# A change to a kernel

A Trainium2 kernel in raw Bass. Each change is traced through the code before it is run; then its result is given, and at the end why.

## The inputs

From the reference program:

~~~python
D_MODEL = 1024
BATCH = 1
SEQ = 256
DEPTH = 2
CHUNK = 64
Q_BLOCK = 128
ROPE_THETA = 500000.0
NORM_EPS = 1e-6
NEG_INF = -1e30
N_EVEN = (DEPTH + 1) // 2
N_ODD = DEPTH // 2
H_A = 8
Q_LORA = 256
KV_LORA = 128
NOPE_A = 64
ROPE_A = 32
V_A = 64
H_B = 8
DH_B = 64
ROT_B = DH_B // 4
H_IDX = 8
D_IDX = 32
ROT_IDX = D_IDX // 4
TOPK_MAX = 256
EVEN_SPLIT_SIZES = (Q_LORA, KV_LORA, ROPE_A, H_B * DH_B, H_B * DH_B, H_B * DH_B, H_IDX * D_IDX, D_IDX, H_IDX)
IN_EVEN = sum(EVEN_SPLIT_SIZES)
MIX_EVEN = H_A * V_A + H_B * DH_B
H_C = 8
DH_C = 64
ROT_C = DH_C // 4
IN_ODD = 3 * H_C * 2 * DH_C
MIX_ODD = H_C * 2 * DH_C
D_FF = 2816
N_EXP = 8
TOP_E = 2
D_FF_E = 3584
kernel_name = 'hybrid_mla_dsa_diffattn_moe_streaming'
_drawn_inputs = setup_inputs
def setup_inputs(seed: int = 0) -> dict:
    key = jax.random.key(seed)
    keys = jax.random.split(key, 32)
    kl = [keys[i] for i in range(32)]
    f32 = jnp.float32
    def w(i, shape, fan_in):
        return jax.random.normal(kl[i], shape, f32) * fan_in ** -0.5
    def gain(i, shape):
        return 1.0 + 0.02 * jax.random.normal(kl[i], shape, f32)
    E, O = N_EVEN, N_ODD
    return {
        'x': jax.random.normal(kl[0], (BATCH, SEQ, D_MODEL), f32),
        'ev_norm_mix': gain(1, (E, D_MODEL)),
        'ev_w_in': w(2, (E, D_MODEL, IN_EVEN), D_MODEL),
        'ev_g_q_lat': gain(3, (E, Q_LORA)),
        'ev_w_uq': w(4, (E, Q_LORA, H_A * (NOPE_A + ROPE_A)), Q_LORA),
        'ev_g_kv_lat': gain(5, (E, KV_LORA)),
        'ev_w_ukv': w(6, (E, KV_LORA, H_A * (NOPE_A + V_A)), KV_LORA),
        'ev_g_idx_k': gain(7, (E, D_IDX)),
        'ev_w_out': w(8, (E, MIX_EVEN, D_MODEL), MIX_EVEN),
        'ev_norm_ffn': gain(9, (E, D_MODEL)),
        'ev_w_gate': w(10, (E, D_MODEL, D_FF), D_MODEL),
        'ev_w_up': w(11, (E, D_MODEL, D_FF), D_MODEL),
        'ev_w_down': w(12, (E, D_FF, D_MODEL), D_FF),
        'od_norm_mix': gain(13, (O, D_MODEL)),
        'od_w_qkv': w(14, (O, D_MODEL, IN_ODD), D_MODEL),
        'od_lambda_q1': 0.1 * jax.random.normal(kl[15], (O, DH_C), f32),
        'od_lambda_k1': 0.1 * jax.random.normal(kl[16], (O, DH_C), f32),
        'od_lambda_q2': 0.1 * jax.random.normal(kl[17], (O, DH_C), f32),
        'od_lambda_k2': 0.1 * jax.random.normal(kl[18], (O, DH_C), f32),
        'od_g_sub': gain(19, (O, 2 * DH_C)),
        'od_w_out': w(20, (O, MIX_ODD, D_MODEL), MIX_ODD),
        'od_norm_ffn': gain(21, (O, D_MODEL)),
        'od_w_router': w(22, (O, D_MODEL, N_EXP), D_MODEL),
        'od_w_gate_e': w(23, (O, N_EXP, D_MODEL, D_FF_E), D_MODEL),
        'od_w_up_e': w(24, (O, N_EXP, D_MODEL, D_FF_E), D_MODEL),
        'od_w_down_e': w(25, (O, N_EXP, D_FF_E, D_MODEL), D_FF_E),
        'final_norm': gain(26, (D_MODEL,)),
    }
def setup_inputs(seed=0):
    import zlib
    import numpy as np
    out = dict(_drawn_inputs(seed))
    spreads = {}
    factors = {'ev_g_q_lat': 3.838,
     'od_norm_mix': 2.691,
     'final_norm': 22.131,
     'od_lambda_k1': 3.233,
     'od_lambda_k2': 5.143,
     'od_g_sub': 3.308,
     'od_norm_ffn': 3.071}
    for name, (base, spread) in spreads.items():
        noise = np.random.default_rng([zlib.crc32(name.encode()), seed]).standard_normal(out[name].shape)
        drawn = base * np.exp(spread * noise) if base else spread * noise
        out[name] = __import__('jax').numpy.asarray(drawn.astype(out[name].dtype))
    for name, factor in factors.items():
        out[name] = (out[name] * factor).astype(out[name].dtype)
    return out
~~~

## The kernel

This version passes the check below. Parts that the changes do not touch are left out, as marked.

~~~python
import math
from contextlib import ExitStack
import concourse.bass as bass
from concourse import mybir
ALU = mybir.AluOpType
ACT = mybir.ActivationFunctionType
AX = mybir.AxisListType
F32 = mybir.dt.float32
F32R = mybir.dt.float32r
I32 = mybir.dt.int32
U32 = mybir.dt.uint32
P = 128
S, D = 256, 1024
T = S // P
KC = D // P
# ... lines 16 to 20 left out
NOPE, ROPE_A, V_A = 64, 32, 64
DH = 64
Q_LORA, KV_LORA = 256, 128
D_IDX = 32
D_FF, D_FF_E, N_EXP = 2816, 3584, 8
# ... lines 26 to 32 left out
RAW, HL = 7, 3
# ... lines 34 to 37 left out
FFN_STEPS = 6
T_QKV = T_FFN + 33
T_OUT1 = T_QKV + 12
T_MOE = T_OUT1 + 4
AHEAD = 3
E_STEPS = D_FF_E // 512
JOB = 6 * E_STEPS
CAP = 96
MAX_OVER = 5
COLS = N_EXP + MAX_OVER
SLOTS = COLS * CAP + 1
EMPTY = COLS * CAP
LAST = N_EXP - 1
# ... lines 51 to 53 left out
assert JOB % RAW == 0 and JOB % HL == 0 and E_STEPS % 2 == 1
# ... lines 55 to 58 left out
def ffn_tiles(n):
    if n == 0:
        return [0, 1], [2, 3], []
    if n < FFN_STEPS - 1:
        b = 4 + 6 * (n - 1)
        return [b, b + 1], [b + 2, b + 3], [b + 4, b + 5]
    if n == FFN_STEPS - 1:
# ... lines 66 to 72 stand in the diff
        return [], [], [(n - 1, [b, b + 1])]
    down = [(n - 2, [b + 4, b + 5]), (n - 1, [b + 6, b + 7])] if n and n % 2 == 0 else []
    return [b, b + 1], [b + 2, b + 3], down
def trunk(nc, a):
    x_in, consts_in, rope_in, out = a["x"], a["consts"], a["rope"], a["out"]
    with ExitStack() as ctx:
        base = 16512
        limit = 229368
        def at(name, offset, shape, dt=F32):
            return nc.alloc_sbuf_tensor_at(name, shape, dt, offset=offset).ap()
# ... lines 83 to 97 left out
        xt_hi, xt_at = sb("xt_hi", [P, KC, S], F32R)
        xt_lo, _ = sb("xt_lo", [P, KC, S], F32R)
        z, z_at = sb("z", [P, T, ZW])
        qa, qa_at = sb("qa", [P, T, H, NOPE + ROPE_A])
        ka, ka_at = sb("ka", [P, T, H, NOPE + ROPE_A])
        qk_t, qk_at = sb("qk_t", [P, 2, KC, S])
# ... lines 104 to 120 left out
        xn = at("xn", z_at + 16384, [P, T, D])
# ... lines 122 to 130 left out
        oc_hi = at("oc_hi", qa_at, [P, 4, S], F32R)
        oc_lo = at("oc_lo", qa_at + 4096, [P, 4, S], F32R)
        last_hi = at("last_hi", z_at + 16384, [P, 2, S], F32R)
        last_lo = at("last_lo", z_at + 18432, [P, 2, S], F32R)
        ht_hi = at("ht_hi", z_at + 8192, [P, 4, S], F32R)
# ... lines 136 to 143 stand in the diff
        y_hi = at("y_hi", qa_at, [CAP, 512], F32R)
        y_lo = at("y_lo", qa_at + 4096, [CAP, 512], F32R)
        sel = at("sel", qa_at + 8192, [P, T, CAP], F32R)
        sel_t = at("sel_t", qa_at + 9216, [CAP, S], F32R)
        ident_r = at("ident_r", qa_at + 10240, [P, P], F32R)
        y = at("y", qa_at, [CAP, D])
        y_got = at("y_got", qk_at, [P, 2 * T, D])
        gained = at("gained", xt_at + 8192, [P, T, 512])
        moe_s = at("moe_s", pr_at + 4928, [P, 240])
        top_i = at("top_i", pr_at + 4864, [P, T, 8], U32)
        over_s = at("over_s", sc_at + 1024, [P, 144])
        wr = at("wr", pr_at + 4096, [P, KC, N_EXP])
        wr_2 = at("wr_2", pr_at + 4352, [P, KC, 2 * N_EXP], F32R)
# ... lines 157 to 165 left out
        ones, _ = sb("ones", [P, P])
        ones_r, _ = sb("ones_r", [P, P], F32R)
        tri_r, _ = sb("tri_r", [P, P], F32R)
        iota_1, _ = sb("iota_1", [P, P])
        chose_r, _ = sb("chose_r", [P, T, 8], F32R)
        hidden = [cst[:, K_HID:K_HID + P], cst[:, K_HID + P:K_HID + P + S]]
        B = [nc.alloc_psum_tensor(f"bank{i}", [P, 512], F32).ap() for i in range(8)]
# ... lines 173 to 388 left out
        pick_0, tmp, spot = pair(48), pair(64), pair(96)
# ... lines 390 to 393 left out
        before = over_s[:, 0:8 * (MAX_OVER + 1)].rearrange("p (o e) -> p o e", e=8)
        picked = over_s[:, 48:80].rearrange("p (k b e) -> p k b e", k=2, b=T)
        @block.scalar
        def _(act):
            act.dma_start(gain_rows[G_MIX0:G_MIX0 + 8, :], a["ev_norm_mix"][0].rearrange("(c p) -> c p", p=P)).then_inc(mix_landed, 16)
            def hi_part(i, size=None):
# ... lines 400 to 403 left out
                act.activation(w_hi[:, i % HL, 0:size], raw[:, i % RAW, 0:size], ACT.Copy).then_inc(hi_ready, 1)
            def hi_piece(i, c):
# ... lines 406 to 409 left out
                part = act.activation(w_hi[:, i % HL, n * c:n * c + n], raw[:, i % RAW, n * c:n * c + n], ACT.Copy)
                if c == 3:
                    part.then_inc(hi_ready, 1)
# ... lines 413 to 421 left out
            def job_hi(j, i):
# ... lines 423 to 425 left out
                act.activation(w_hi[:, g % HL, :], raw[:, g % RAW, :], ACT.Copy).then_inc(hi_ready, 1)
# ... lines 427 to 439 left out
            def qkv_unit(k):
                c0 = QKV_COLS[k]
                act.wait_ge(tile_used, T_QKV + 2 * k + 2)
                act.activation(z[:, 0, c0:c0 + 512], B[2 * (k % 2)][:, :], ACT.Copy, scale=stat[:, 4:5]).then_inc(unit_out[11 + k], 1)
            def in_unit(q, b=0):
                c0, c1 = IN_COLS[q]
                act.wait_ge(tile_used, IN_TILES[q][1] + 1)
                act.activation(z[:, b, c0:c1], B[2 * (q % 2) + b][:, 0:c1 - c0], ACT.Copy, scale=stat[:, b:b + 1]).then_inc(unit_out[q], 1)
# ... lines 448 to 466 left out
            def first_quarters(c0):
                n = size_of[0] // 4
                for c in (c0, c0 + 1):
                    part = act.activation(w_hi[:, 0, n * c:n * c + n], raw[:, 0, n * c:n * c + n], ACT.Copy)
                    part.then_inc(hi_ready if c == 3 else first_hi, 1)
# ... lines 472 to 516 left out
            act.activation(q0[:, 0:512], B[6][:, 0:512], ACT.Copy, scale=stat[:, 8:9]).then_inc(unit_out[5], 1)
            act.activation(q0[:, 512:768], B[4][:, 0:256], ACT.Copy, scale=stat[:, 8:9]).then_inc(unit_out[6], 1)
            hi_part(7)
            act.wait_ge(tile_used, T_UKV + 1)
            for q in range(2):
# ... lines 522 to 524 left out
                act.activation(z[:, 0, V_MLA + 256 * q:V_MLA + 256 * q + 256].rearrange("p (h d) -> p h d", h=4),
                               src[:, :, NOPE:], ACT.Copy, scale=stat[:, 10:11]).then_inc(unit_out[7 + q], 1)
            hi_part(8)
            def turn(first, n, dst):
                for g in range(n):
                    if (first + g) % 2 == 0 or 10 <= first + g < 14:
                        act.wait_ge(turn_t, first + g + 1)
                        d, parts, width = dst(g)
                        act.activation(d, B[turn_bank(first + g)][0:parts, 0:width], ACT.Copy).then_inc(turn_s, 1)
# ... lines 534 to 588 left out
            def attend_odd(half, beside):
                for i in range(H + 2):
                    n = H * half + i
                    u = 4 * H + n
                    if i >= 2:
# ... lines 594 to 597 left out
                        act.activation(pt[:, v % 2].rearrange("p k q -> p (k q)")[:, 0:nk], B[6][:, 0:nk], ACT.Copy)\
# ... lines 599 to 618 left out
            act.activation(ones_r, ones, ACT.Copy).then_inc(wr_split, 1)
            act.activation(tri_r, tri, ACT.Copy).then_inc(wr_split, 1)
# ... lines 621 to 624 left out
            for n in range(FFN_STEPS + 1):
# ... lines 626 to 639 left out
                if d:
                    c = 4 if n < FFN_STEPS else 2
                    for b in range(T):
                        act.wait_ge(f_t, 2 * (n - 1) + b + 1)
                        dst, bank = ht_hi if n < FFN_STEPS else last_hi, B[f_bank(n - 1, b)]
                        act.activation(dst[:, 0:c, b * P:b * P + P], bank[:, 0:c * P].rearrange("p (c t) -> p c t", c=c),
                                       ACT.Copy).then_inc(f_thi, 1)
# ... lines 647 to 680 left out
            act.activation(stat[:, 95:96], ones[:, 0:1], ACT.Exp)
# ... lines 682 to 696 left out
            act.activation(ident_r, ident, ACT.Copy).then_inc(wr_split, 1)
            fill_o(1, 1, 1)
            act.wait_ge(wr_gained, 1)
            act.activation(wr_2[:, :, 0:N_EXP], wr[:, :, :], ACT.Copy).then_inc(wr_split, 1)
            def scale_rows(b):
                act.wait_ge(rows_gained, 1 + 2 * b)
                act.wait_ge(inv_ready, 8 + b)
                act.activation(xn[:, b], xn[:, b], ACT.Copy, scale=stat[:, 6 + b:7 + b]).then_inc(rows_scaled, 1)
# ... lines 705 to 707 left out
            def fill_plain(b, c0, n, bank):
                filled[1] += 1
                act.wait_ge(fill_t, filled[1])
                act.activation(xt_hi[:, c0:c0 + n, b * P:b * P + P], B[bank][:, 0:n * P].rearrange("p (c t) -> p c t", c=n), ACT.Copy)\
# ... lines 712 to 718 left out
            token_squares(6, [1])
            root(7, 1)
            scale_rows(1)
# ... lines 722 to 735 stand in the diff
                    g, u, d = job_tiles(n)
                    for i in g + u:
                        if i >= AHEAD:
                            job_hi(j, i)
                    if g:
                        act.wait_ge(tile_used, j * JOB + T_MOE + g[-1] + 1)
                        if n:
                            act.wait_ge(m_h, j * E_STEPS + n)
                        act.activation(sg[0:CAP, 0], B[0][0:CAP, :], ACT.Silu).then_inc(m_silu, 1)
                    for m, pair in d:
                        act.wait_ge(m_t, j * E_STEPS + m + 1)
                        act.activation(ht_hi[:, :, turned(m)], B[h_bank(m)][:, 0:4 * CAP].rearrange("p (c t) -> p c t", c=4), ACT.Copy)\
                           .then_inc(m_thi, 1)
                    for m, pair in d:
                        job_hi(j, pair[0])
                        if n == E_STEPS and not last:
                            take_next(j)
                        job_hi(j, pair[1])
                    if last and n == 1:
                        act.wait_ge(y_stored, j * 16 + 16)
                        act.activation(stat[:, 92:93], ones[:, 0:1], ACT.Copy).then_inc(rows_all_stored, 1)
                        act.wait_ge(gap_ready, 1)
                        act.activation(moe_s[:, 32:34], moe_s[:, 32:34], ACT.Exp).then_inc(gate_exp, 1)
                    if last and n == 4:
                        act.wait_ge(sel_turned, 1)
                        act.activation(sel_t[:, :], B[1][0:CAP, 0:S], ACT.Copy).then_inc(sel_t_ready, 1)
            def leave(j):
                act.wait_ge(y_stored, j * 16 + 16)
                for i in range(AHEAD):
                    if i:
                        act.wait_ge(tile_used, j * JOB + T_MOE + JOB - 2 + i)
                        act.activation(y[:, 512 * (i - 1):512 * i], B[4 + i][0:CAP, :], ACT.Copy).then_inc(y_out, 1)
# ... lines 768 to 772 left out
            with act.Fori(0, n_over + LAST) as j:
                job(j)
                leave(j)
            end = n_over + LAST
            job(end, last=True)
            act.activation(stat[:, 93:94], ones[:, 0:1], ACT.Sqrt)
            act.wait_ge(tile_used, end * JOB + T_MOE + JOB - 1)
            act.activation(y_hi[:, :], B[5][0:CAP, :], ACT.Copy).then_inc(y_hi_ready, 1)
            act.wait_ge(tile_used, end * JOB + T_MOE + JOB)
            act.activation(y[:, 512:], B[6][0:CAP, :], ACT.Copy).then_inc(y_hi_ready, 1)
# ... lines 783 to 792 left out
            for b in range(T):
                act.wait_ge(half_gained, b + 1)
                act.activation(x[:, b, 0:512], gained[:, b], ACT.Copy, scale=stat[:, LAST_MS + b:LAST_MS + b + 1])\
                   .then_inc(done_1 if b else done, 1)
        @block.gpsimd
        def _(pool):
            pool.memset(ones[:, :], 1.0).then_inc(ones_set, 1)
# ... lines 800 to 814 left out
            def rotate(qk, n):
# ... lines 816 to 826 left out
                pool.tensor_tensor(x1, x1, t2, ALU.subtract)
# ... lines 828 to 850 left out
            pool.tensor_tensor(wr[:, :, :], wr[:, :, :], gains[:, G_FFN1:G_FFN1 + KC].unsqueeze(2).to_broadcast([P, KC, N_EXP]), ALU.mult)\
                .then_inc(wr_gained, 1)
            pool.wait_ge(gain_row_landed, 16)
            for b, c0, n, added_so_far in ((0, 0, D, 7), (1, 0, 512, 7), (1, 512, 512, 9)):
                pool.wait_ge(x_added, added_so_far)
                pool.tensor_tensor(xn[:, b, c0:c0 + n], x[:, b, c0:c0 + n], gain_row[:, c0:c0 + n], ALU.mult).then_inc(rows_gained, 1)
# ... lines 857 to 863 left out
            link(pool.tensor_tensor(first_row[:, LAST:N_EXP], number[:, 7:8], first_row[:, LAST:N_EXP], ALU.add))
            pool.tensor_tensor(row_of, spot, first_row.unsqueeze(1).to_broadcast([P, T, N_EXP]), ALU.add)
            link(pool.tensor_tensor(rank, cum, ov, ALU.subtract))
            link(pool.tensor_scalar(moved, rank, float(CAP), float((LAST - 1) * CAP - 1), ALU.mult, ALU.add))
            link(pool.tensor_tensor(moved, moved, first_row, ALU.subtract))
            link(pool.tensor_scalar(picked[:, 0], spot, float(CAP), None, ALU.is_gt))
            link(pool.tensor_tensor(picked[:, 0], picked[:, 0], moved.unsqueeze(1).to_broadcast([P, T, N_EXP]), ALU.mult))
            link(pool.tensor_tensor(row_of, row_of, picked[:, 0], ALU.add))
            for k, one in enumerate((pick_0, tmp)):
                ins = pool.tensor_tensor(picked[:, k], one, row_of, ALU.mult)
# ... lines 874 to 882 left out
            link(pool.tensor_scalar(number[:, 0:MAX_OVER + 1], before[:, :, 0], float(LAST), None, ALU.min))
# ... lines 884 to 886 left out
            for b in range(T):
                for k in range(2):
                    pool.indirect_dma_start(slot_rows, bass.IndirectOffsetOnAxis(ap=rows[:, 2 * b + k:2 * b + k + 1], axis=0), xn[:, b], None)\
# ... lines 890 to 899 left out
        def _(dve):
# ... lines 901 to 905 left out
            def lo_part(i):
                size = size_of[i]
                dve.wait_ge(hi_ready, i + 1)
                dve.tensor_tensor(w_lo[:, i % HL, 0:size], raw[:, i % RAW, 0:size], w_hi[:, i % HL, 0:size].bitcast(F32),
                                  ALU.subtract).then_inc(lo_ready, 1)
            def lo_piece(i, c):
# ... lines 912 to 914 left out
                part = dve.tensor_tensor(w_lo[:, i % HL, n * c:n * c + n], raw[:, i % RAW, n * c:n * c + n],
                                         w_hi[:, i % HL, n * c:n * c + n].bitcast(F32), ALU.subtract)
                if c == 3:
                    part.then_inc(lo_ready, 1)
# ... lines 919 to 946 left out
            def fill(gain, banks):
                for g in banks:
# ... lines 949 to 951 left out
                    for c in mine:
                        scale = gains[:, gain(c):gain(c) + 1]
                        dve.scalar_tensor_tensor(xt_lo[:, c, :], B[4 + g][:, (c % 2) * S:(c % 2 + 1) * S], scale,
                                                 xt_hi[:, c, :].bitcast(F32), ALU.mult, ALU.subtract).then_inc(fill_lo, 1)
# ... lines 956 to 965 left out
            def fill_block(b, gain):
                for k in range(2):
                    counts["chunks"] += 4
                    dve.wait_ge(fill_hi, counts["chunks"])
                    for c in range(4 * k, 4 * k + 4):
                        dve.scalar_tensor_tensor(xt_lo[:, c, b * P:b * P + P], B[block_bank(b, k)][:, (c % 4) * P:(c % 4 + 1) * P],
                                                 gains[:, gain(c):gain(c) + 1], xt_hi[:, c, b * P:b * P + P].bitcast(F32),
                                                 ALU.mult, ALU.subtract).then_inc(fill_lo, 1)
            def fill_o(layer, half, b):
# ... lines 975 to 978 left out
                if layer:
                    dve.scalar_tensor_tensor(dst, src, gains[:, G_SUB:G_SUB + 1], hi, ALU.mult, ALU.subtract).then_inc(o_filled_lo, 1)
                else:
                    dve.tensor_tensor(dst, src, hi, ALU.subtract).then_inc(o_filled_lo, 1)
            def add_out(layer, b, quarters=(0, 1)):
                for q in quarters:
# ... lines 985 to 988 left out
                    part = x[:, b, 512 * q:512 * q + 512]
                    dve.tensor_tensor(part, B[out_bank(layer, b, q)][:, :], part, ALU.add).then_inc(x_added, 1)
# ... lines 991 to 1024 left out
            for k in range(2):
                dve.wait_ge(lat_filled_hi, 2 + k)
                for c in range(2 * k, min(2 * k + 2, 3)):
                    dve.scalar_tensor_tensor(lat_lo[:, c, :], B[4 + k][:, (c % 2) * S:(c % 2 + 1) * S],
                                             gains[:, G_QL + c:G_QL + c + 1], lat_hi[:, c, :].bitcast(F32),
                                             ALU.mult, ALU.subtract).then_inc(lat_filled_lo, 1)
            dve.wait_ge(small_landed, 16 * 6)
            dve.wait_ge(rest_landed, 16)
            dve.tensor_scalar(iota_1, iota, 1.0, None, ALU.add).then_inc(iota_ready, 1)
# ... lines 1034 to 1147 left out
            def add_down(n, tiles):
                for half in range(2):
                    dve.wait_ge(tile_used, T_FFN + tiles[min(half, len(tiles) - 1)] + 1)
                    for b in range(T):
# ... lines 1152 to 1154 left out
                        part = x[:, b, 512 * half:512 * half + 512]
                        dve.tensor_tensor(part, B[down_bank(k)][:, :], part, ALU.add).then_inc(f_add, 1)
                    yield
            for n in range(FFN_STEPS + 1):
# ... lines 1159 to 1161 left out
                if n == FFN_STEPS:
                    lo_part(T_FFN + d[0])
                    next(adds)
                    for b in range(T):
                        dve.wait_ge(f_thi, 2 * (n - 1) + b + 1)
                        dve.tensor_tensor(last_lo[:, :, b * P:b * P + P], B[4 - b][:, 0:2 * P].rearrange("p (c t) -> p c t", c=2),
                                          last_hi[:, :, b * P:b * P + P].bitcast(F32), ALU.subtract).then_inc(f_tlo, 1)
# ... lines 1169 to 1180 left out
                if d:
                    for b in range(T):
                        dve.wait_ge(f_thi, 2 * (n - 1) + b + 1)
                        dve.tensor_tensor(ht_lo[:, :, b * P:b * P + P], B[f_bank(n - 1, b)].rearrange("p (c t) -> p c t", c=4),
                                          ht_hi[:, :, b * P:b * P + P].bitcast(F32), ALU.subtract).then_inc(f_tlo, 1)
# ... lines 1186 to 1195 left out
            def add_last(b):
                for half in range(2):
# ... lines 1198 to 1202 left out
                    part = x[:, b, 512 * half:512 * half + 512]
                    dve.tensor_tensor(part, B[2 * half + b][:, :], part, ALU.add).then_inc(f_add, 1)
# ... lines 1205 to 1267 left out
            def head_squares(g, h0):
                for h in (h0, h0 + 1):
                    part = z[:, g % 2, 512 * (g // 2) + 2 * DH * h:512 * (g // 2) + 2 * DH * h + 2 * DH]
                    one = dve.tensor_tensor_reduce(z[:, g % 2, D + 2 * DH * h:D + 2 * DH * h + 2 * DH], part, part, 1.0 / (2 * DH), 0.0,
                                                   ALU.mult, ALU.add, stat[:, HEAD_MS + 4 * g + h:HEAD_MS + 4 * g + h + 1])
                link(one)
# ... lines 1274 to 1329 left out
            dve.tensor_tensor(wr_2[:, :, N_EXP:], wr[:, :, :], wr_2[:, :, 0:N_EXP].bitcast(F32), ALU.subtract).then_inc(wr_split_lo, 1)
            def first_lo_piece(c):
                g, part = T_MOE, slice(512 * c, 512 * c + 512)
                if c == 0:
                    dve.wait_ge(hi_ready, g + 1)
                one = dve.tensor_tensor(w_lo[:, g % HL, part], raw[:, g % RAW, part], w_hi[:, g % HL, part].bitcast(F32), ALU.subtract)
                if c == 3:
                    one.then_inc(lo_ready, 1)
# ... lines 1338 to 1344 left out
            def fill_plain(b, c0, n, bank):
                counts["chunks"] += n
                dve.wait_ge(fill_hi, counts["chunks"])
                dve.tensor_tensor(xt_lo[:, c0:c0 + n, b * P:b * P + P], B[bank][:, 0:n * P].rearrange("p (c t) -> p c t", c=n),
                                  xt_hi[:, c0:c0 + n, b * P:b * P + P].bitcast(F32), ALU.subtract).then_inc(fill_lo, n)
            def add_quarter(c0):
                part = x[:, 1, c0:c0 + 256]
                dve.tensor_tensor(part, B[3][:, c0 - 512:c0 - 256], part, ALU.add).then_inc(x_added, 1)
# ... lines 1353 to 1356 left out
            add_quarter(512)
            add_quarter(768)
            fill_plain(1, 4, 2, block_bank(1, 1))
            fill_plain(1, 6, 2, 3)
# ... lines 1361 to 1368 stand in the diff
            counts["squares"] += 1
            dve.wait_ge(squares, counts["squares"])
            dve.tensor_scalar(stat[:, 7:8], stat[:, 7:8], 1.0, EPS, ALU.mult, ALU.add).then_inc(var_ready, 1)
            dve.wait_ge(logits_turned, 1)
            turned_2 = B[1][:, 0:T * 2 * N_EXP].rearrange("p (b e) -> p b e", b=T)
            link(dve.tensor_copy(lg, turned_2[:, :, N_EXP:]))
            link(dve.tensor_tensor(lg, turned_2[:, :, 0:N_EXP], lg, ALU.add))
            for b in range(T):
                one = dve.max(top[:, b], lg[:, b])
            link(one)
            for b in range(T):
                one = dve.max_index(top_i[:, b], top[:, b], lg[:, b])
            link(one)
            link(dve.tensor_copy(pick, top_i[:, :, 0:2]))
            link(dve.tensor_tensor(picks, iota_e.unsqueeze(1).unsqueeze(1).to_broadcast([P, T, 2, N_EXP]),
                                   pick.unsqueeze(3).to_broadcast([P, T, 2, N_EXP]), ALU.is_equal))
# ... lines 1385 to 1390 left out
            link(dve.tensor_tensor(gap, top[:, :, 1], top[:, :, 0], ALU.subtract))
            dve.tensor_tensor(gap, gap, stat[:, 6:8], ALU.mult).then_inc(gap_ready, 1)
            chose = chose_r[:, :, :].bitcast(F32)
            dve.wait_ge(chosen, 1)
            dve.wait_ge(iota_ready, 1)
            dve.wait_ge(places, 1)
            for b in range(T):
                link(dve.scalar_tensor_tensor(spot[:, b, 0:1], B[6 + b][:, 0:1], 1.0, chose[:, b, 0:1], ALU.add, ALU.mult))
            for b in range(T):
                one = dve.tensor_scalar(sel[:, b, :], iota_1[:, 0:CAP], spot[:, b, 0:1], None, ALU.is_equal)
            one.then_inc(sel_ready, 1)
            dve.wait_ge(counted, 1)
            link(dve.tensor_scalar(ov, B[5][:, 0:8], float(CAP), None, ALU.is_gt))
            link(dve.scalar_tensor_tensor(ov, B[5][:, 0:8], float(2 * CAP), ov, ALU.is_gt, ALU.add))
            link(dve.tensor_tensor_scan(cum, ones[:, 0:8], ov, 0.0, ALU.mult, ALU.add))
            dve.tensor_copy(over[:, 0:1], cum[:, 7:8]).then_inc(routed, 1)
            for b in range(T):
                one = dve.scalar_tensor_tensor(spot[:, b], B[6 + b][:, 0:8], 1.0, chose[:, b], ALU.add, ALU.mult)
            one.then_inc(spots_ready, 1)
            dve.wait_ge(routed, 1)
# ... lines 1411 to 1418 stand in the diff
            dve.engine_nop().then_inc(xg_hi_ready, 2)
            job_lo(0, 1)
            job_lo(0, 2)
            def pick_rows():
                for b in range(T):
                    for k, one in enumerate((pick_0, tmp)):
                        link(dve.tensor_tensor_reduce(picked[:, 0, b], one[:, b], row_of[:, b], 1.0, 0.0, ALU.mult, ALU.add,
                                                      row_at[:, 2 * b + k:2 * b + k + 1]))
            def rows_to_add():
                dve.wait_ge(rows_known, 1)
                spot_7, row_7 = spot[:, :, LAST], row_of[:, :, LAST]
# ... lines 1430 to 1436 left out
            def gates():
# ... lines 1438 to 1440 left out
                link(dve.tensor_tensor(gate_1, gate_0, gap, ALU.mult))
                dve.tensor_tensor(gate_7, gate_0, pick_0[:, :, LAST], ALU.mult)
                link(dve.tensor_tensor(part_7, gate_1, tmp[:, :, LAST], ALU.mult))
                link(dve.tensor_tensor(gate_7, gate_7, part_7, ALU.add))
            def select_last():
                for b in range(T):
                    one = dve.tensor_scalar(sel[:, b, :], iota_1[:, 0:CAP], spot[:, b, LAST:N_EXP], None, ALU.is_equal)
                one.then_inc(sel_ready, 1)
            def add_rows(b, k):
                dve.wait_ge(y_got_landed, 16 * 2 * T)
                link(dve.scalar_tensor_tensor(x[:, b], y_got[:, 2 * b + k], small(36 + 2 * k + b, 1), x[:, b], ALU.mult, ALU.add))
            def job(j, last=False):
                for n in range(E_STEPS + 1):
# ... lines 1454 to 1458 left out
                    for m, pair in d:
                        dve.wait_ge(m_thi, j * E_STEPS + m + 1)
                        dve.tensor_tensor(ht_lo[:, :, turned(m)], B[h_bank(m)][:, 0:4 * CAP].rearrange("p (c t) -> p c t", c=4),
                                          ht_hi[:, :, turned(m)].bitcast(F32), ALU.subtract).then_inc(m_tlo, 1)
                    if n == E_STEPS:
# ... lines 1464 to 1467 left out
                    else:
# ... lines 1469 to 1471 left out
                        dve.wait_ge(m_silu, j * E_STEPS + n + 1)
                        if n >= 2:
                            dve.wait_ge(m_t, j * E_STEPS + n - 1)
# ... lines 1475 to 1489 left out
            with dve.Fori(0, n_over + LAST) as j:
# ... lines 1491 to 1493 left out
            job(n_over + LAST, last=True)
            add_rows(1, 1)
            dve.wait_ge(late_landed, 32)
            def add_scattered(k):
                b, half = k % 2, k // 2
                part = x[:, b, 512 * half:512 * half + 512]
                dve.wait_ge(scattered, k + 1)
                dve.scalar_tensor_tensor(part, B[SCATTER_BANKS[k]][:, :], gate_7[:, b:b + 1], part, ALU.mult, ALU.add).then_inc(added, 1)
            dve.wait_ge(y_hi_ready, 1)
            dve.tensor_tensor(y_lo[:, :], B[5][0:CAP, :], y_hi[:, :].bitcast(F32), ALU.subtract).then_inc(y_lo_ready, 1)
# ... lines 1504 to 1519 left out
        def _(pe):
# ... lines 1521 to 1524 left out
            def with_hi(out_ap, l_hi, l_lo, r_hi, first):
                pe.matmul(out_ap, l_hi, r_hi, start=first, stop=False)
                pe.matmul(out_ap, l_lo, r_hi, start=False, stop=False)
            def with_lo(out_ap, l_hi, r_lo, last):
                return pe.matmul(out_ap, l_hi, r_lo, start=False, stop=last)
            def hi_of(i, c, width, c0=0, n=None):
                n = width if n is None else n
                return w_hi[:, i % HL, c * width + c0:c * width + c0 + n]
            def lo_of(i, c, width, c0=0, n=None):
                n = width if n is None else n
                return w_lo[:, i % HL, c * width + c0:c * width + c0 + n]
# ... lines 1536 to 1547 left out
            def chunk_filled(kc, first):
                if first:
                    pe.wait_ge(fill_lo, chunks_filled[0] - KC + kc + 1)
            def fill_block(b, halves=(0, 1)):
# ... lines 1552 to 1555 left out
                chunks_filled[0] += KC
            def in_half(q, half):
# ... lines 1558 to 1561 left out
                for b in range(T):
                    for c in range(4):
                        kc = 4 * half + c
# ... lines 1565 to 1569 left out
                        chunk_filled(kc, q == 0 and b == 0)
                        with_hi(B[2 * (q % 2) + b][:, 0:width], xt_hi[:, kc, b * P:b * P + P], xt_lo[:, kc, b * P:b * P + P],
                                hi_of(tile, c, width), kc == 0)
# ... lines 1573 to 1575 left out
                for b in range(T):
                    for c in range(4):
                        kc = 4 * half + c
                        m = with_lo(B[2 * (q % 2) + b][:, 0:width], xt_hi[:, kc, b * P:b * P + P], lo_of(tile, c, width), kc == KC - 1)
# ... lines 1580 to 1582 left out
            def out_half(layer, half, b, q):
# ... lines 1584 to 1587 left out
                bank = B[out_bank(layer, b, q)]
                for c in range(4):
                    with_hi(bank[:, :], o_hi[:, c, b * P:b * P + P], o_lo[:, c, b * P:b * P + P], hi_of(tile, c, 512),
# ... lines 1591 to 1594 left out
                for c in range(4):
                    m = with_lo(bank[:, :], o_hi[:, c, b * P:b * P + P], lo_of(tile, c, 512), half == 1 and c == 3)
# ... lines 1597 to 1607 left out
            def first_unit(tile, base, added, n_added):
                for b in range(T):
                    for k in range(2):
                        pe.wait_ge(hi_ready, tile + k + 1)
                        for c in range(4):
                            kc = 4 * k + c
                            pe.wait_ge(fill_lo, base + KC * b + kc + 1)
# ... lines 1615 to 1617 left out
                        for c in range(4):
                            kc = 4 * k + c
# ... lines 1620 to 1625 left out
            def qkv_half(k, half):
                tile = T_QKV + 2 * k + half
                pe.wait_ge(hi_ready, tile + 1)
                for b in range(T):
                    for c in range(4):
                        kc = 4 * half + c
# ... lines 1632 to 1636 left out
                for b in range(T):
                    for c in range(4):
                        kc = 4 * half + c
# ... lines 1640 to 1828 left out
            def ffn_products(tiles, bank, w, by_block=False):
                per = KC // len(tiles)
                for k, i in enumerate(tiles):
                    pe.wait_ge(hi_ready, T_FFN + i + 1)
                    for b in range(T):
                        if b and by_block:
                            yield
                        for c in range(per):
                            kc = per * k + c
# ... lines 1838 to 1840 left out
                    for b in range(T):
                        for c in range(per):
                            kc = per * k + c
# ... lines 1844 to 1846 left out
            def ffn_turn(n, b):
# ... lines 1848 to 1852 left out
                bank = B[f_bank(n, b)]
# ... lines 1854 to 1856 left out
            for n in range(FFN_STEPS):
# ... lines 1858 to 1873 left out
                if d:
                    pe.wait_ge(f_tlo, 2 * n)
                    for half, i in enumerate(d):
# ... lines 1877 to 1885 left out
                        for b in range(T):
                            k = 4 * (n - 1) + 2 * half + b
                            for c in range(4):
                                m = with_lo(B[down_bank(k)][:, :], ht_hi[:, c, b * P:b * P + P], lo_of(T_FFN + i, c, 512), c == 3)
# ... lines 1890 to 1895 left out
            for b in range(T):
                pe.wait_ge(f_tlo, 2 * (FFN_STEPS - 1) + b + 1)
                for half in range(2):
                    for c in range(2):
                        m = three(B[2 * half + b][:, :], last_hi[:, c, b * P:b * P + P], last_lo[:, c, b * P:b * P + P],
                                  hi_of(tile, c, 1024, 512 * half, 512), lo_of(tile, c, 1024, 512 * half, 512), c == 0, c == 1)
# ... lines 1902 to 2003 left out
            def router(b, chunks):
                for c in chunks:
                    pe.wait_ge(fill_lo, FILL_MOE + KC * b + c + 1)
                    x_hi, x_lo = xt_hi[:, c, b * P:b * P + P], xt_lo[:, c, b * P:b * P + P]
                    pe.matmul(B[0][0:2 * N_EXP, b * P:b * P + P], wr_2[:, c, :], x_hi, start=(c == 0), stop=False)
                    m = pe.matmul(B[0][0:2 * N_EXP, b * P:b * P + P], wr_2[:, c, :], x_lo, start=False, stop=(c == KC - 1))
                if b == 1 and c == KC - 1:
# ... lines 2011 to 2016 left out
            for g, bank in enumerate((block_bank(1, 1), 3)):
                pe.wait_ge(x_added, 8 + g)
                for k in range(2):
                    c = 4 + 2 * g + k
                    m = pe.transpose(B[bank][:, k * P:k * P + P], x[:, 1, c * P:c * P + P], ident)
                m.then_inc(fill_t, 1)
                router(0, range(3 + 2 * g, 5 + 2 * g))
            router(0, range(7, KC))
            router(1, range(KC))
            keep_busy(2)
            pe.wait_ge(logits_copied, 1)
            for b in range(T):
                m = pe.transpose(B[1][:, b * 2 * N_EXP:(b + 1) * 2 * N_EXP], lg_t[0:2 * N_EXP, b * P:b * P + P],
                                 ident[0:2 * N_EXP, 0:2 * N_EXP])
# ... lines 2031 to 2043 left out
                    for c in range(4 * half, 4 * half + 4):
                        m = pe.transpose(B[1 + 2 * half][:, (c % 4) * CAP:(c % 4 + 1) * CAP], xg_tok[:, c * P:c * P + P], ident[0:CAP, 0:CAP])
                    m.then_inc(gathered, 1)
            def turn_sel():
                pe.wait_ge(sel_ready, 2)
                for b in range(T):
                    m = pe.matmul(B[1][0:CAP, b * P:b * P + P], sel[:, b, :], ident_r[:, :], start=True, stop=True)
                m.then_inc(sel_turned, 1)
            pe.wait_ge(sel_ready, 1)
            pe.wait_ge(rows_scaled, T)
            for bank, c0, n in FIRST_ROWS:
                for c in range(c0, c0 + n):
                    for b in range(T):
                        m = pe.matmul(B[bank][:, (c - c0) * CAP:(c - c0) * CAP + CAP], xn[:, b, c * P:c * P + P],
                                      sel[:, b, :].bitcast(F32), start=(b == 0), stop=(b == 1))
                m.then_inc(first_gathered, 1)
            def job(j, last=False):
                def products(tiles, bank, first=False):
                    for k, i in enumerate(tiles):
                        g = T_MOE + i
                        if first:
                            pe.wait_ge(xg_lo_ready, 2 * j + k + 1)
# ... lines 2066 to 2076 stand in the diff
                    if n >= 2:
                        pe.wait_ge(m_tlo, j * E_STEPS + n - 1)
                    for c in range(4):
                        m = pe.transpose(B[h_bank(n)][:, c * CAP:c * CAP + CAP], hh[0:CAP, n % 2, c * P:c * P + P], ident[0:CAP, 0:CAP])
                    m.then_inc(m_t, 1)
                for n in range(E_STEPS + 1):
                    g, u, d = job_tiles(n)
                    if g:
                        if n:
                            pe.wait_ge(m_silu, j * E_STEPS + n)
# ... lines 2087 to 2091 left out
                    if d and n < E_STEPS:
                        turn_h(n - 2)
                        turn_h(n - 1)
                    if u:
                        if n:
                            pe.wait_ge(m_h, j * E_STEPS + n)
                        products(u, 2)
                    for s, pair in d:
                        pe.wait_ge(m_tlo, j * E_STEPS + s + 1)
                        if s == 0:
                            pe.wait_ge(y_out, j * 2 + 2)
                        for half, i in enumerate(pair):
# ... lines 2104 to 2114 stand in the diff
            pe.wait_ge(routed, 1)
            n_over = pe.value_load(over[0:1, 0:1], min_val=0, max_val=MAX_OVER)
            with pe.Fori(0, n_over + LAST) as j:
                job(j)
            job(n_over + LAST, last=True)
# ... lines 2120 to 2152 left out
def _shape_constants():
# ... lines 2154 to 2157 left out
    c[:, K_TRI:K_TRI + P] = np.triu(np.ones((P, P)), 1)
# ... lines 2159 to 2185 left out
~~~

## The check

Each version is built for the chip and then run in the instruction-level simulator with its race detector on. The run must end, and the outputs must be finite and agree with the reference within bounds. A version can fail by a data race, a semaphore race, a deadlock, NaN or inf, wrong values, a read of memory that it has not written, or a refusal by the build. The simulator fills memory that was never written with NaN and refuses most reads of bytes that still belong to an earlier tile.

## Change 1, to the kernel above

~~~diff
--- before.py
+++ after.py
@@ -66,7 +66,9 @@
         return [28], [29], [30, 31]
     return [], [], [32]
 def turned(n):
-    return slice((n % 2) * CAP, (n % 2) * CAP + CAP)
+    return slice((n % 2) * P, (n % 2) * P + CAP)
+def turned_wide(n):
+    return slice((n % 2) * P, (n % 2) * P + P)
 def job_tiles(n):
     b = 4 * n + 4 * max(0, (n - 1) // 2)
     if n == E_STEPS:
@@ -136,8 +138,8 @@
         ht_lo = at("ht_lo", z_at + 12288, [P, 4, S], F32R)
         o_a = at("o_a", qa_at, [P, T, 512])
         lg_t = at("lg_t", qa_at + 4096, [P, S])
-        xg_hi = at("xg_hi", xt_at, [P, KC, CAP], F32R)
-        xg_lo = at("xg_lo", xt_at + 4096, [P, KC, CAP], F32R)
+        xg_hi = at("xg_hi", xt_at, [P, KC, P], F32R)
+        xg_lo = at("xg_lo", xt_at + 4096, [P, KC, P], F32R)
         xg_tok = at("xg_tok", xt_at + 8192, [CAP, D])
         zeros = at("zeros", qa_at, [P, D])
         gain_row = at("gain_row", idx_at, [P, D])
@@ -722,14 +724,14 @@
             job_hi(0, 1)
             for k, (bank, c0, n) in enumerate(FIRST_ROWS):
                 act.wait_ge(first_gathered, k + 1)
-                act.activation(xg_hi[:, c0:c0 + n, :], B[bank][:, 0:n * CAP].rearrange("p (c t) -> p c t", c=n), ACT.Copy)\
+                act.activation(xg_hi[:, c0:c0 + n, 0:CAP], B[bank][:, 0:n * CAP].rearrange("p (c t) -> p c t", c=n), ACT.Copy)\
                    .then_inc(first_xg_hi, 1)
             job_hi(0, 2)
             def take_next(j):
                 act.wait_ge(tile_used, j * JOB + T_MOE + job_tiles(E_STEPS - 1)[1][-1] + 1)
                 for k in range(2):
                     act.wait_ge(gathered, j * 2 + 2 + k + 1)
-                    act.activation(xg_hi[:, 4 * k:4 * k + 4, :], B[1 + 2 * k][:, 0:4 * CAP].rearrange("p (c t) -> p c t", c=4), ACT.Copy)\
+                    act.activation(xg_hi[:, 4 * k:4 * k + 4, 0:CAP], B[1 + 2 * k][:, 0:4 * CAP].rearrange("p (c t) -> p c t", c=4), ACT.Copy)\
                        .then_inc(xg_hi_ready, 1)
             def job(j, last=False):
                 for n in range(E_STEPS + 1):
@@ -1361,8 +1363,8 @@
             def take_next(j):
                 for k in range(2):
                     dve.wait_ge(xg_hi_ready, j * 2 + 2 + k + 1)
-                    e = dve.tensor_tensor(xg_lo[:, 4 * k:4 * k + 4, :], B[1 + 2 * k][:, 0:4 * CAP].rearrange("p (c t) -> p c t", c=4),
-                                          xg_hi[:, 4 * k:4 * k + 4, :].bitcast(F32), ALU.subtract)
+                    e = dve.tensor_tensor(xg_lo[:, 4 * k:4 * k + 4, 0:CAP], B[1 + 2 * k][:, 0:4 * CAP].rearrange("p (c t) -> p c t", c=4),
+                                          xg_hi[:, 4 * k:4 * k + 4, 0:CAP].bitcast(F32), ALU.subtract)
                     e.then_inc(xg_lo_ready, 1)
             dve.wait_ge(logits, 1)
             dve.tensor_copy(lg_t[0:2 * N_EXP, :], B[0][0:2 * N_EXP, 0:S]).then_inc(logits_copied, 1)
@@ -1411,8 +1413,8 @@
             n_over = dve.value_load(over[0:1, 0:1], min_val=0, max_val=MAX_OVER)
             for k, (bank, c0, n) in enumerate(FIRST_ROWS):
                 dve.wait_ge(first_xg_hi, k + 1)
-                one = dve.tensor_tensor(xg_lo[:, c0:c0 + n, :], B[bank][:, 0:n * CAP].rearrange("p (c t) -> p c t", c=n),
-                                        xg_hi[:, c0:c0 + n, :].bitcast(F32), ALU.subtract)
+                one = dve.tensor_tensor(xg_lo[:, c0:c0 + n, 0:CAP], B[bank][:, 0:n * CAP].rearrange("p (c t) -> p c t", c=n),
+                                        xg_hi[:, c0:c0 + n, 0:CAP].bitcast(F32), ALU.subtract)
                 if c0 == 0 or c0 + n == KC:
                     one.then_inc(xg_lo_ready, 1)
             dve.engine_nop().then_inc(gathered, 2)
@@ -2066,11 +2068,11 @@
                         pe.wait_ge(hi_ready, j * JOB + g + 1)
                         for c in range(4):
                             kc = 4 * k + c
-                            with_hi(B[bank][0:CAP, :], xg_hi[:, kc, :], xg_lo[:, kc, :], hi_of(g, c, 512), kc == 0)
+                            with_hi(B[bank][:, :], xg_hi[:, kc, :], xg_lo[:, kc, :], hi_of(g, c, 512), kc == 0)
                         pe.wait_ge(lo_ready, j * JOB + g + 1)
                         for c in range(4):
                             kc = 4 * k + c
-                            m = with_lo(B[bank][0:CAP, :], xg_hi[:, kc, :], lo_of(g, c, 512), kc == KC - 1)
+                            m = with_lo(B[bank][:, :], xg_hi[:, kc, :], lo_of(g, c, 512), kc == KC - 1)
                         m.then_inc(tile_used, 1)
                 def turn_h(n):
                     pe.wait_ge(m_h, j * E_STEPS + n + 1)
@@ -2104,11 +2106,11 @@
                             k = T_MOE + i
                             pe.wait_ge(hi_ready, j * JOB + k + 1)
                             for c in range(4):
-                                with_hi(B[5 + half][0:CAP, :], ht_hi[:, c, turned(s)], ht_lo[:, c, turned(s)], hi_of(k, c, 512),
+                                with_hi(B[5 + half][:, :], ht_hi[:, c, turned_wide(s)], ht_lo[:, c, turned_wide(s)], hi_of(k, c, 512),
                                         s == 0 and c == 0)
                             pe.wait_ge(lo_ready, j * JOB + k + 1)
                             for c in range(4):
-                                m = with_lo(B[5 + half][0:CAP, :], ht_hi[:, c, turned(s)], lo_of(k, c, 512), n == E_STEPS and c == 3)
+                                m = with_lo(B[5 + half][:, :], ht_hi[:, c, turned_wide(s)], lo_of(k, c, 512), n == E_STEPS and c == 3)
                             m.then_inc(tile_used, 1)
                         if s == E_STEPS - 3:
                             turn_h(E_STEPS - 1)
~~~

### Trace

1. Hunks, in order.
   - `turned(n)` now starts at `(n % 2) * P` instead of `(n % 2) * CAP`. The new `turned_wide(n)` gives all 128 columns.
   - `xg_hi` and `xg_lo` grow from `[P, KC, CAP]` to `[P, KC, P]`, at the same offsets `xt_at` and `xt_at + 4096`.
   - ACT writes `xg_hi[..., 0:CAP]`, both for the first job and in `take_next`.
   - DVE writes `xg_lo[..., 0:CAP]` and reads `xg_hi[..., 0:CAP]`, in the same two places.
   - PE gate/up products write `B[bank][:, :]` with 128 stationary columns.
   - PE down products write `B[5 + half][:, :]` and read `turned_wide(s)`.
   - No semaphore, wait or increment changes.

2. Space for `xg`. Each row is 8 × 128 × 4 = 4096 bytes per partition. `xg_hi` covers `xt_at + 0..4095` and `xg_lo` covers `xt_at + 4096..8191`, while `xg_tok` and `gained` start at `xt_at + 8192`. The two buffers abut and do not overlap each other or `xg_tok`. `xt_hi` is 8 × 256 × 4 = 8192 bytes, so both lie inside it.

3. Slots for `ht`. `turned(0)` is 0..95 and `turned(1)` is 128..223. `turned_wide` is 0..127 and 128..255. `ht_hi` has S = 256 columns, so the last index 255 is in bounds. ACT writes and DVE reads and writes use `turned`, and PE reads use the matching `turned_wide` with the same parity. For s = 0, 1 and 6 the slots are 0, 1 and 0. Slot lifetimes are as before, because parity alone selects the slot.

4. Who writes `xg_hi[:, :, 96:128]` before PE first reads it? No line does so under that name. The bytes are those of `xt_hi`: `xg_hi` chunk kc lies on 512 bytes of `xt_hi`, two chunks per 1024-byte row. `xg_hi` therefore covers `xt_hi` chunks 0..3 and `xg_lo` covers chunks 4..7. For this layer `xt_hi` is filled for both token blocks; the printed last calls are `fill_plain(1, 4, 2, ...)` and `fill_plain(1, 6, 2, 3)`. The router waits `pe.wait_ge(fill_lo, FILL_MOE + KC * b + c + 1)` for every c and both b, then reads `xt_hi[:, c, b * P:b * P + P]`. The gap bytes are thus written, finite, and produced by ACT as F32R. They are explicit aliases at fixed offsets, the way this kernel reuses the region throughout, so no Tile ownership applies.

5. Is the write of those gap bytes ordered before the new PE read? ACT writes, `fill_hi` lets DVE subtract, DVE raises `fill_lo`, and PE waits on it in the router before the jobs. The chain reaches PE. Later printed writes to the region touch only `0:CAP`, in the first-row copies and in `take_next` on both engines, so the gap stays untouched for all trips j = 0 to `n_over + LAST`. Lines 104 to 120, 122 to 130 and 157 to 165 are left out, so another alias in the old 1024-byte tails cannot be excluded, but no printed name is placed there.

6. Who writes the `ht` gap columns 96..127 and 224..255? In the dense FFN, ACT writes `ht_hi[:, 0:c, b * P:b * P + P]` with c = 4 and b = 0, 1, and DVE writes `ht_lo` over the same span. Every byte from `z_at + 8192` to `z_at + 16384` is therefore written at that stage. Afterwards the odd layer may overwrite it as `z`: `qkv_unit` copies projections. These are finite F32 values of moderate size. No NaN fill remains.

7. Could the unrounded F32 bits be refused when read as F32R? The operand is `ht_hi` or `ht_lo`, declared F32R, and its writers under that name write F32R. The alias is by address only. The Trainium skill does not say that a matmul inspects this. The dtype of the new operand equals the old one; its width changes, and for odd `s` its start. This is left as a small risk.

8. Order for the `ht` gap. PE passes `pe.wait_ge(m_tlo, j * E_STEPS + s + 1)` before the down product. DVE raises `m_tlo` after waiting for `m_thi` from ACT. DVE and ACT reach those lines long after their `z` work in program order, and the Trainium skill's PSUM page describes their queues as strict FIFO. `head_squares` is also closed by `link(one)`. Pool's work on `z` feeds the attention that precedes the later residual and router steps; parts of that are left out.

9. Do stale columns contaminate useful rows? The skill's TensorE page gives the product as `lhsT.T @ rhs`. Stationary column t decides output partition t only, so columns 96..127 affect rows 96..127 of B[0], B[2], B[5] and B[6]. Readers take `B[0][0:CAP, :]` for Silu, `B[4 + i][0:CAP, :]` for y, and `B[5][0:CAP, :]` for `y_hi` and `y_lo`. `hh[0:CAP, ...]` feeds the transpose with `ident[0:CAP, 0:CAP]`. The read of bank 2 for hh is in lines left out, but the change does not enlarge it. Garbage does not travel.

10. Accumulation state. `start` is `kc == 0` for products and `s == 0 and c == 0` for down. The first matmul now writes four quadrants, so its clear covers all four. Later matmuls in the group have the same shape, and `stop` is unchanged. The extra quadrant is started and accumulated consistently.

11. PSUM conflicts in the new quadrant, partitions 96..127. Could another engine still read full-height data there?
    - DVE reads `B[5][:, 0:8]` before raising `routed`, and PE waits `routed` before job 0.
    - DVE reads `B[6 + b][:, 0:8]` for `spots_ready` after `routed`. PE first writes B[6] in down step s = 0, behind `m_tlo`, which DVE raises later in program order.
    - The first-row copies from `B[bank][:, 0:n * CAP]` are full height. They overlapped partitions 0..95 of the same banks already, and `xg_lo_ready` gates the products on the DVE subtract.
    - In the loop, products for n > 0 wait on `m_silu` for bank 0 and `m_h` for bank 2. Down at s = 0 waits `y_out` at `j * 2 + 2`.
    
    These waits gate the whole instruction, so the fourth quadrant is held with the other three.

12. Legality. 128 stationary columns and 512 output columns fill one bank, and partitions start at 0. The strided ACT and DVE views `[:, c0:c0 + n, 0:CAP]` keep shape (128, n, 96), equal to the rearranged PSUM side. They are legal SBUF patterns with steps only along the free dimension.

13. Weighing. The riskiest new access is the PE read of `ht_hi`/`ht_lo` gap columns holding old `z` data. The full-width FFN writes close initialisation, and `pe.wait_ge(m_tlo, ...)` closes order. The `xg` gap is closed by the router's `fill_lo` waits. Remaining doubt lies in left-out aliases and the F32R origin. The forecast is a pass.

Verdict before the run: it passes the check (chance of passing: 84 in 100).

### Result

The version read memory that it had not written, or went out of bounds.

~~~text
RuntimeError: Attempt to read data for sbuf tensor xg_hi_96 (id: 53) accessed memory that's potentially conflicting with
  - xt_hi_53 (line 84, 
~~~

## Trying a fix

The message, cut after `line 84,`, refuses a read of `xg_hi` because bytes in it still belong to `xt_hi`. The first such read is a gate product: it takes `xg_hi[:, kc, :]`, now 128 columns, while ACT writes only `0:CAP` under that name. Columns 96 to 127 keep the router's `xt_hi` bytes; finite content and order do not transfer them. The change of the stationary operand to full width, with `0:CAP` stores, set this off. `xg_lo` has the same gap, and so have columns 96 to 127 and 224 to 255 of `ht_hi` and `ht_lo`, read through `turned_wide(s)`, likely last owned by `z`. A repair that keeps the full-width products must write all these gaps under the new names, after the older readers and before PE first reads them. The first-row copies stand there, and later trips leave the gaps alone.

~~~diff
--- before.py
+++ after.py
@@ -725,6 +725,9 @@
             for k, (bank, c0, n) in enumerate(FIRST_ROWS):
                 act.wait_ge(first_gathered, k + 1)
+                act.activation(xg_hi[:, c0:c0 + n, CAP:P], ones[:, 0:P - CAP].unsqueeze(1).to_broadcast([P, n, P - CAP]), ACT.Copy)
                 act.activation(xg_hi[:, c0:c0 + n, 0:CAP], B[bank][:, 0:n * CAP].rearrange("p (c t) -> p c t", c=n), ACT.Copy)\
                    .then_inc(first_xg_hi, 1)
+            for s in range(2):
+                act.activation(ht_hi[:, :, s * P + CAP:s * P + P], ones[:, 0:P - CAP].unsqueeze(1).to_broadcast([P, 4, P - CAP]), ACT.Copy)
             job_hi(0, 2)
             def take_next(j):
@@ -1414,8 +1417,11 @@
             for k, (bank, c0, n) in enumerate(FIRST_ROWS):
                 dve.wait_ge(first_xg_hi, k + 1)
+                dve.tensor_copy(xg_lo[:, c0:c0 + n, CAP:P], ones[:, 0:P - CAP].unsqueeze(1).to_broadcast([P, n, P - CAP]))
                 one = dve.tensor_tensor(xg_lo[:, c0:c0 + n, 0:CAP], B[bank][:, 0:n * CAP].rearrange("p (c t) -> p c t", c=n),
                                         xg_hi[:, c0:c0 + n, 0:CAP].bitcast(F32), ALU.subtract)
                 if c0 == 0 or c0 + n == KC:
                     one.then_inc(xg_lo_ready, 1)
+            for s in range(2):
+                dve.tensor_copy(ht_lo[:, :, s * P + CAP:s * P + P], ones[:, 0:P - CAP].unsqueeze(1).to_broadcast([P, 4, P - CAP]))
             dve.engine_nop().then_inc(gathered, 2)
             dve.engine_nop().then_inc(xg_hi_ready, 2)
~~~

Every gap column gets a finite F32R value under the name that PE reads. The `xg` fills precede the increments of `first_xg_hi` and `xg_lo_ready`; the `ht` fills precede those of `m_thi` and `m_tlo`. `first_gathered` puts them after the router. No count or allocation changes, and the extra output rows are never copied out. The risks are a left-out alias or late user in the `ht` gaps and a refused broadcast operand on ACT; both look small. Chance of passing: 85 in 100.

The patched version passed the check.

The pass confirms that writing the padding under the names that PE reads removes the refusal. It cures the fault and keeps the full-width products; the price is extra ACT and DVE writes. The `xg` fills were not run without the `ht` fills, so the need for the `ht` fills is not proven. "The extra output rows are never copied out" rests in part on the left-out read of bank 2. The patched version was not run on a chip.

## Why change 1 failed

The rule comes from the check: most reads of bytes that still belong to an earlier tensor are refused, whatever finite values they hold, and a matmul's operand is among them. Before change 1 the stationary operand was `CAP` columns wide, and every column of it was written under its own name first.

A chip would likely not be harmed: by the Trainium skill's `lhsT.T @ rhs`, stationary columns 96..127 reach only output partitions 96..127, and the printed readers take `0:CAP`. By the same argument the fills leave rows 0..95 of the products as they were: they meet the check's rule on whose bytes are read and do not correct a wrong result. No chip run is shown.

The trace in hindsight. Step 4 went wrong. It asked who writes `xg_hi[:, :, 96:128]`, answered "No line does so under that name", then closed with "They are explicit aliases at fixed offsets ... so no Tile ownership applies". That bytes written as one tensor could be read as another was assumed, against the stated check, so the answer already in the step was the failure.

Step 6 makes the same error for `ht`: it names later `z` writes over the gap, then settles for finite values with "No NaN fill remains". A second refusal there is likely but was not shown, since the first stopped the simulator and the patched version fills both gaps at once. Step 5 argues order, which was not the question. Step 13 carries the mistake into the forecast. The byte and column ranges in steps 2 to 4 and the column argument of step 9 hold on recount.

To carry over. When a matmul operand is widened past the columns its producers write, check that the padding is written under that tensor's own name after any overlapping tensor was written; finite bytes left there by another tensor do not satisfy this checker, even where the result rows are unused.
